# A change to a kernel

A Trainium2 kernel in raw Bass. Each change is traced through the code before it is run; then its result is given, and at the end why.

## The inputs

From the reference program:

~~~python
D_MODEL = 1024
BATCH = 1
SEQ = 128
DEPTH = 2
DEC_BATCH = 1
DEC_SEQ = 512
PAST_LEN = 128
GRID_W = 64
HEAD_DIM = 64
NA_HEADS = 8
NA_WIDTH = NA_HEADS * HEAD_DIM
FNET_GROUPS = 4
FNET_GROUP_DIM = 128
FNET_WIDTH = FNET_GROUPS * FNET_GROUP_DIM
WIN_ROWS = 8
WIN_COLS = 16
D_FF = 2816
N_SUB = 3
N_MOD = 3 * N_SUB
IN_WIDTH = 3 * NA_WIDTH + FNET_WIDTH + 2 * D_MODEL
Q_BLOCK = 128
ATTN_SCALE = HEAD_DIM ** -0.5
ALPHA = (2 * DEPTH) ** 0.25
BETA = (8 * DEPTH) ** -0.25
LN_EPS = 1e-5
NEG_INF = -1e30
kernel_name = 'hybrid_fnet_natten_macaron_deepnorm_step'
_drawn_inputs = setup_inputs
def setup_inputs(seed: int = 0) -> dict:
    key = jax.random.key(seed)
    ks = jax.random.split(key, 20)
    nrm = lambda k_, shape, s: jax.random.normal(k_, shape, jnp.float32) * s
    return {
        'x_prompt': nrm(ks[0], (BATCH, SEQ, D_MODEL), 1.0),
        'x_sample': nrm(ks[1], (DEC_BATCH, DEC_SEQ, D_MODEL), 1.0),
        'cache_k': nrm(ks[2], (DEC_BATCH, DEPTH, NA_HEADS, PAST_LEN, HEAD_DIM), 1.0),
        'cache_v': nrm(ks[3], (DEC_BATCH, DEPTH, NA_HEADS, PAST_LEN, HEAD_DIM), 1.0),
        'c': nrm(ks[4], (DEC_BATCH, D_MODEL), 1.0),
        'c_ctx': nrm(ks[5], (D_MODEL,), 1.0),
        'w_ada': nrm(ks[6], (DEPTH, D_MODEL, N_MOD * D_MODEL), 0.5 * D_MODEL ** -0.5),
        'b_ada': nrm(ks[7], (DEPTH, N_MOD * D_MODEL), 0.01),
        'ln_g': 1.0 + nrm(ks[8], (DEPTH, N_SUB, D_MODEL), 0.01),
        'ln_b': nrm(ks[9], (DEPTH, N_SUB, D_MODEL), 0.01),
        'w_ff1_up': nrm(ks[10], (DEPTH, D_MODEL, 2 * D_FF), D_MODEL ** -0.5),
        'w_ff1_down': nrm(ks[11], (DEPTH, D_FF, D_MODEL), BETA * D_FF ** -0.5),
        'w_in': nrm(ks[12], (DEPTH, D_MODEL, IN_WIDTH), D_MODEL ** -0.5),
        'rpb': nrm(ks[13], (DEPTH, NA_HEADS, 2 * WIN_ROWS - 1, 2 * WIN_COLS - 1), 0.02),
        'w_fourier': nrm(ks[14], (DEPTH, FNET_WIDTH, D_MODEL), BETA * FNET_WIDTH ** -0.5),
        'w_na_out': nrm(ks[15], (DEPTH, NA_WIDTH, D_MODEL), BETA * NA_WIDTH ** -0.5),
        'w_out': nrm(ks[16], (DEPTH, D_MODEL, D_MODEL), BETA * D_MODEL ** -0.5),
        'w_ff2_up': nrm(ks[17], (DEPTH, D_MODEL, 2 * D_FF), D_MODEL ** -0.5),
        'w_ff2_down': nrm(ks[18], (DEPTH, D_FF, D_MODEL), BETA * D_FF ** -0.5),
    }
def setup_inputs(seed=0):
    import zlib
    import numpy as np
    out = dict(_drawn_inputs(seed))
    spreads = {}
    factors = {'cache_k': 8.0, 'cache_v': 8.0, 'b_ada': 4.264, 'rpb': 8.0, 'w_na_out': 3.68}
    for name, (base, spread) in spreads.items():
        noise = np.random.default_rng([zlib.crc32(name.encode()), seed]).standard_normal(out[name].shape)
        drawn = base * np.exp(spread * noise) if base else spread * noise
        out[name] = __import__('jax').numpy.asarray(drawn.astype(out[name].dtype))
    for name, factor in factors.items():
        out[name] = (out[name] * factor).astype(out[name].dtype)
    return out
~~~

## The kernel

This version passes the check below. Parts that the changes do not touch are left out, as marked.

~~~python
import numpy as np
from contextlib import ExitStack
import concourse.bass as bass
import concourse.mybir as mybir
F32 = mybir.dt.float32
F32R = mybir.dt.float32r
BF16 = mybir.dt.bfloat16
ALU = mybir.AluOpType
ACT = mybir.ActivationFunctionType
AX_X = mybir.AxisListType.X
P = 128
D = 1024
KD = D // P
DEPTH = 2
LAT, CTX = 512, 128
T = LAT + CTX
HT = T // 2
# ... lines 18 to 20 left out
GRID_W, ROWS = 64, LAT // 64
WIN = 16
# ... lines 23 to 28 left out
QTILE = 16
# ... lines 30 to 38 left out
ADA_SUB = 3 * KD
TILES = 92
# ... lines 41 to 43 left out
SEVEN = 16
# ... lines 45 to 53 left out
class Count:
    def __init__(self, sem, per_layer, first=0):
        self.sem, self.per_layer, self.first = sem, per_layer, first
        self.base, self.n = first, 0
    def at(self, back=0):
        return self.base + (self.n - back)
    def next(self, k=1):
        self.n += k
        return self.at()
# ... lines 63 to 71 left out
    for (c, base, n), (_, s) in zip(kept, steps):
        c.base, c.n = base, n + trips * s
def check_counts(counts):
    for c in counts:
        assert c.at() == c.first + DEPTH * c.per_layer, (c.sem, c.at(), c.first, c.per_layer)
def build(nc, a):
    ctx = ExitStack()
    with ctx:
        def sb(name, shape, dt=F32):
            return ctx.enter_context(nc.sbuf_tensor(name, shape, dt))
        def sem(name):
            return ctx.enter_context(nc.semaphore(name))
# ... lines 84 to 88 left out
        w_raw = sb("w_raw", [P, 2, 16, P])
        w_hi = sb("w_hi", [P, 2, 16, P], F32R)
        w_lo = sb("w_lo", [P, 2, 16, P], F32R)
# ... lines 92 to 110 left out
        def at(name, off, shape, dt=F32):
            size = 4 * int(np.prod(shape[1:]))
            assert off + size <= zone_bytes, (name, off + size)
            return nc.alloc_sbuf_tensor_at(name, shape, dt, offset=z0 + off)
# ... lines 115 to 128 left out
        def spare(name, hi, lo):
            return at(name + "_hi", hi, [P, 16, P], F32R), at(name + "_lo", lo, [P, 16, P], F32R)
        spare_f = spare("spare_f", 5120, 13312)
# ... lines 132 to 148 left out
        spare_h = spare("spare_h", 61440, 81920)
        spare_v = spare("spare_v", 66048, 76288)
        spare_g = (at("spare_g_hi", 21504, [P, 16, P], F32R), None)
        u_rows = nc.alloc_sbuf_tensor_at("u_rows", [P, 2 * KD, T], F32R, offset=u0)
        def kept_block(w, j):
            hi, lo = w
# ... lines 155 to 160 left out
        spare_o = [spare("spare_o0", 0, 8192), spare("spare_o1", 16384, 24576)]
# ... lines 162 to 196 left out
        def bank(u, b, lo, hi, p0=0, p1=P):
# ... lines 198 to 204 left out
        def turned(i, lo, hi):
            return psum[:, 2 + i % 2, lo:hi]
# ... lines 207 to 220 left out
        s_cst = sem("const_loaded")
        s_gath = sem("bias_gathered")
# ... lines 223 to 228 stand in the diff
        s_ada0 = [sem(f"first_ada_loaded{k}") for k in range(KD)]
        s_craw = [sem(f"c_loaded{v}") for v in range(2)]
# ... lines 231 to 243 left out
        s_dve = sem("vector_step")
# ... lines 245 to 269 left out
        s_kv = sem("kv_stored")
        s_out = sem("y_stored")
        s_wsum = sem("weight_sum_ready")
# ... lines 273 to 283 left out
        def pe_met():
            nc.tensor.sem_inc(s_stands["pe"], 1)
        def act_met():
            nc.scalar.sem_inc(s_stands["act"], 1)
        def dve_met():
            nc.vector.sem_inc(s_stands["dve"], 1)
        s_stands = {e: sem("wait_taken_" + e) for e in ("pe", "act", "dve")}
        block = ctx.enter_context(nc.Block())
        def make(which, **other):
            per = dict(PER_LAYER)
            sems = dict(
# ... lines 295 to 301 stand in the diff
            return {k: Count(sems[k], per[k], first.get(k, 0)) for k in which}
        @block.sync
        def _(sp):
            def chunks_of(k):
                for j in range(2):
                    if k < ON_PE:
                        sp.dma_start(first_row[2 * k + j], a["ada_first"][j * ON_PE + k]).then_inc(s_ada0[k], 16)
                    else:
                        sp.dma_start(first_w[2 * k + j], a["ada"][j * KD + k]).then_inc(s_ada0[k], 16)
# ... lines 311 to 314 left out
            def first_tile(s):
                sp.dma_start(w_raw[:, s, :, :], a["wstream"][s]).then_inc(s_wload[s], 16)
# ... lines 317 to 335 left out
            for t in range(2, 20):
                sp.wait_ge(s_wsplit, t - 1)
                sp.dma_start(w_raw[:, t % 2, :, :], a["wstream"][t]).then_inc(s_wload[t % 2], 16)
# ... lines 339 to 343 left out
            with sp.Fori(10, DEPTH * TILES // 2) as j:
                for s in range(2):
                    sp.wait_ge(s_wsplit, j * 2 + (s - 1))
                    sp.dma_start(w_raw[:, s, :, :], a["wstream"][j * 2 + s]).then_inc(s_wload[s], 16)
            for h in range(2):
                for k in range(KD):
                    cols = slice(h * HT, (h + 1) * HT)
# ... lines 351 to 356 stand in the diff
            tile, use = C["tile"], C["use"]
            slot = [0]
            def products(out, left, right, first, last):
                (lh, ll), (rh, rl) = left, right
                pe.matmul(out, lh, rh, start=first, stop=False)
                pe.matmul(out, lh, rl, start=False, stop=False)
                return pe.matmul(out, ll, rh, start=False, stop=last)
            def take(spare=None):
                pe.wait_ge(s_wsplit, tile.at())
                tile.next()
                if spare is not None:
                    return spare
                slot[0] ^= 1
                return w_hi[:, slot[0] ^ 1, :, :], w_lo[:, slot[0] ^ 1, :, :]
            def started(mm, tiles=1):
                mm.then_inc(s_wstart, tiles)
            class Tiles:
                def __init__(self):
                    self.left = 0
                def block(self, n=1):
# ... lines 377 to 549 left out
            def seven_products(i):
# ... lines 551 to 555 left out
                for _ in range(2):
# ... lines 557 to 561 left out
                    for j, (out, mv, start, copied) in enumerate(order):
                        if copied:
                            pe.wait_ge(s_snap, C["snap"].at(-copied))
                        if j < 6:
                            pe.wait_ge(s_opsplit, C["opsplit"].next())
                        else:
                            pe.wait_ge(s_wsplit, tile.at())
                            tile.next()
                        hi, lo = operand(w_hi, j, slot[0]), operand(w_lo, j, slot[0])
# ... lines 571 to 582 left out
            def ffn(pending):
                if pending:
                    first_up()
                else:
                    opening()
                for group, size in enumerate(GROUPS):
                    def up(i):
                        tiles = Tiles()
                        for m in range(2):
                            pair = tiles.block(16)
                            for h in range(2):
                                u = next_use()
                                for b in range(2):
                                    for k in range(KD):
                                        wh, wl = [w[:, b * KD + k, :] for w in pair]
                                        rh, rl = half(Uh, Ul, h)(k)
                                        out = bank(u, b, 0, HT)
                                        m1 = pe.matmul(out, wh, rh, start=(k == 0), stop=False)
                                        tiles.started(m1)
                                        pe.matmul(out, wh, rl, start=False, stop=False)
                                        mm = pe.matmul(out, wl, rh, start=False, stop=(k == KD - 1))
                                filled(mm)
                    if group == 0:
                        pairs((size - EARLY) // 2, 2, 4, up)
                    else:
                        if group == 1:
                            pe.wait_ge(s_tlow, C["tlow"].next(4))
                        start = use_no[0]
                        over(pe, size // 2, [(tile, 2), (use, 4), (C["prod"], 14), (C["opsplit"], 12), (C["snap"], 8)],
                             seven_products, pe_met)
                        use_no[0] = start + 2 * size
                    made = C["h"].at()
                    C["h"].next(2 * size)
                    def hidden_ready(k):
                        pe.wait_ge(s_h, made + max(2 * EARLY if group == 0 else 2, 2 * (k + 1)))
                    if group < 2:
                        if size == 8:
                            pairs(2, 2, 4, lambda i: down(8, Hh, Hl, 0, 4, Tiles(), hidden_ready))
                        else:
                            down(size, Hh, Hl, 0, KD, Tiles(), hidden_ready)
                down_halves(size, Hh, Hl, lambda h, k: hidden_ready(k), [spare_f, spare_g])
            def attention(hh):
                def pair_evacuated(p):
                    back = next(b for b in range(4) if (use_no[0] - 1 - b) % 4 == p)
                    pe.wait_ge(s_free, use.at(back))
# ... lines 628 to 764 left out
            def mixing(first):
# ... lines 766 to 839 left out
                down_halves(KD, Mh, Ml, merged_ready, spare_o)
            pe.sem_inc(s_wstart, 1)
            for l in range(DEPTH):
                ffn(l > 0)
                mixing(l == 0)
                ffn(True)
# ... lines 846 to 849 left out
            check_counts(C.values())
        @block.scalar
        def _(act):
# ... lines 853 to 859 stand in the diff
                    C["wraw"].next(16)
                act.wait_ge(s_wload[r], C["wraw"].at())
# ... lines 862 to 871 stand in the diff
                if j == 0:
                    r = raw_slot[0]
                    raw_slot[0] ^= 1
                    op_raw[0] = r
                    if r == 0:
                        C["wraw"].next(16)
                    act.wait_ge(s_wload[r], C["wraw"].at())
                    C["whi"].next()
                if OPERANDS[j][0] == "sum":
                    act.wait_ge(s_wsum, C["wsum"].next())
                act.activation(two_rows(operand(w_hi, j, w_slot[0])), operand_source(op_raw[0], j), ACT.Copy)\
                    .then_inc(s_ophi if j < 6 else s_whi, 1)
            def first_operands():
                act.wait_ge(s_wstart, C["whi"].at(-1))
                for j in range(4):
                    round_operand(j)
            def other_operands():
                act.wait_ge(s_wstart, C["whi"].at(-1))
                for j in range(4, 7):
                    round_operand(j)
            def copy_product(n, bank_):
                act.activation(snaps[:, n, :], bank_, ACT.Copy).then_inc(s_snap, 1)
                C["snap"].next()
            def seven_products(at, prepare):
# ... lines 896 to 900 left out
                act.wait_ge(s_add, C["add"].at(1))
# ... lines 902 to 907 left out
                act.wait_ge(s_add, C["add"].at())
# ... lines 909 to 940 left out
            def round_token_sums(k):
                act.wait_ge(s_tsum, C["tsum"].next(6))
                act.activation(token_split(Th, k), snaps[:, :, :], ACT.Copy).then_inc(s_thi, 1)
# ... lines 944 to 962 left out
            def load_ada(chunk, s):
                act.dma_start(ada_w[:, s, :], a["ada"][chunk]).then_inc(s_aload[s], 16)
            def ada_pair():
                for s in (1, 0):
# ... lines 967 to 969 left out
                    act.wait_ge(s_adone, c)
# ... lines 971 to 986 left out
            def finish(l, s, h, between=None):
                for k in range(KD):
# ... lines 989 to 998 left out
                    act.activation(X[:, k, h * HT:(h + 1) * HT], X[:, k, h * HT:(h + 1) * HT], ACT.Identity,
                                   bias=lnb[:, col:col + 1], scale=lng[:, col:col + 1]).then_inc(s_y, 1)
# ... lines 1001 to 1005 left out
            def last_products(l, s, spares, more, late):
                round_tile()
                act.wait_ge(s_free, use.at())
                for i, spare in enumerate(spares):
                    round_tile(1 + i, spare)
                for _ in range(late):
                    ada_pair()
                skip(KD // 2 + 1)
                squares(0)
                deviation(use_no[0], 0)
                if more:
                    round_tile(len(spares))
                act.wait_ge(s_mods, C["mods"].next())
                finish(l, s, 0, {0: [lambda: round_tile(len(spares))]} if more else None)
                skip(KD // 2 - 1)
# ... lines 1021 to 1049 left out
            def opening():
                def first_input(h, k):
# ... lines 1052 to 1057 left out
                    for lo, hi, v in SEGS[h]:
                        q = act.activation(u32_opening(h, k)[:, lo - h * HT:hi - h * HT], X[:, k, lo:hi],
                                           ACT.Identity, bias=mods[0][:, v, k:k + 1],
                                           scale=mods[0][:, v, KD + k:KD + k + 1])
                    q.then_inc(s_u32, 1)
                    act.wait_ge(s_u32, i + 1)
                    act.activation(Uh[:, k, h * HT:(h + 1) * HT], u32_opening(h, k), ACT.Copy).then_inc(s_fu, 1)
# ... lines 1065 to 1070 left out
                def condition(v):
                    act.wait_ge(s_craw[v], 16)
# ... lines 1073 to 1088 stand in the diff
                gate_half()
                ada_pair()
                for _ in range(3):
                    gate_half()
                ada_pair()
            def ffn(l, s):
                if l or s:
                    first_up(l, s)
                else:
                    opening()
                for group, size in enumerate(GROUPS):
                    if group == 0:
                        round_tile()
                        gate_half()
                        ada_pair()
                        gate_half()
                        round_token_sums(0)
                        round_tile()
                        gate_half()
                        round_token_sums(1)
                        gate_half()
                    else:
                        seven_run(size)
                    if group == 0:
                        down_tiles_of_six()
                        skip(KD)
                    if group == 1:
                        down_tiles(DOWN_PAIRS)
                        skip(KD)
                last_products(l, s, [spare_f, spare_g], not (s and l == DEPTH - 1), LATE_PAIRS)
            def attention():
                for n in range(STEPS + 1):
                    if n < STEPS:
                        for i in units(n):
                            w = width(i)
                            act.wait_ge(s_max, C["max"].next())
                            act.activation(pr[:, i % 4, 0:w], pr[:, i % 4, 0:w], ACT.Exp, bias=stat[:, i % 8, 0:1],
                                           scale=-1.0, accum_out=stat[:, i % 8, 2:3]).then_inc(s_exp, 1)
                            C["exp"].next()
                    if n >= 1:
                        for b in units(n - 1):
# ... lines 1130 to 1133 left out
                            act.activation(PT[:, b % 4, 0:w], turned(b, 0, w), ACT.Copy).then_inc(s_ptc, 1)
# ... lines 1135 to 1157 left out
            def store_context(l, hh):
                act.wait_ge(s_free, use.at())
                act.dma_start(a["new_k"][l * 2 + hh], kT[:, :, LAT:T]).then_inc(s_kv, 16)
                act.dma_start(a["new_v"][l * 2 + hh], V[:, 7, :]).then_inc(s_kv, 16)
                C["kv"].next(32)
            def mixing(l):
# ... lines 1164 to 1191 left out
                def gates(i):
                    for pair in range(2):
# ... lines 1194 to 1208 left out
                        round_tile()
                        skip(4)
                start = use_no[0]
                over(act, 2, [(use, 16), (C["full"], 16), (C["func"], 8), (C["mrg"], 8), (C["ada"], 8),
                              (C["wraw"], 48), (C["whi"], 6)], gates, act_met)
                use_no[0] = start + 32
                last_products(l, 1, spare_o, True, 0)
            for l in range(DEPTH):
                ffn(l, 0)
                mixing(l)
                ffn(l, 2)
            squares(1)
            deviation(use_no[0], 1)
            finish(DEPTH - 1, 2, 1)
            check_counts(C.values())
            act.wait_ge(s_kv, DEPTH * PER_LAYER["kv"])
            act.wait_ge(s_aload[0], (DEPTH * 3 * ADA_SUB // 2 + 1) * 16)
        @block.vector
        def _(dve):
            C = make("use full func h mods u32 u mean sum sq sqsum added std xc xn att kv max sc exp of fill fev pt o mix mrg ada dve whi ophi opsplit wsum prod snap late add hsum hhi tsum thi tlow".split())
# ... lines 1229 to 1234 stand in the diff
                if spare is None:
                    hi, lo = w_hi[:, w_slot[0], :, :], w_lo[:, w_slot[0], :, :]
                    w_slot[0] ^= 1
                elif spare[1] is not None:
                    hi, lo = [w[:, :, :] for w in spare]
                dve.wait_ge(s_whi, C["whi"].next())
                if spare is not None and spare[1] is None:
                    lo = u_rows[:, :, HT:HT + 256].rearrange("p (a b) n -> p a b n", a=2)[:, :, 0:4, :]
                    dve.tensor_tensor(lo, in_rows(w_raw[:, r, :, :]), in_rows(spare[0][:, :, :]).bitcast(F32),
                                      ALU.subtract).then_inc(s_wsplit, 1)
                else:
                    dve.tensor_tensor(lo, w_raw[:, r, :, :], hi.bitcast(F32), ALU.subtract).then_inc(s_wsplit, 1)
            op_raw = [0]
            def low_operand(j):
                if j == 0:
                    op_raw[0] = raw_slot[0]
                    raw_slot[0] ^= 1
                if j < 6:
                    dve.wait_ge(s_ophi, C["ophi"].next())
                    C["opsplit"].next()
                else:
                    dve.wait_ge(s_whi, C["whi"].next())
                dve.tensor_tensor(two_rows(operand(w_lo, j, w_slot[0])), operand_source(op_raw[0], j),
                                  two_rows(operand(w_hi, j, w_slot[0])).bitcast(F32), ALU.subtract)\
                    .then_inc(s_opsplit if j < 6 else s_wsplit, 1)
            def weight_sums():
                r = op_raw[0]
                dve.wait_ge(s_opsplit, C["opsplit"].at())
                mark(dve.tensor_tensor(part_sum(0), part(r, 2), part(r, 3), ALU.add), "wsum")
                dve.wait_ge(s_wsum, C["wsum"].at())
                mark(dve.tensor_tensor(part_sum(1), part_sum(0), part(r, 0), ALU.subtract), "wsum")
                mark(dve.tensor_tensor(part_sum(2), part(r, 0), part(r, 2), ALU.subtract), "wsum")
                dve.wait_ge(s_wsum, C["wsum"].at(1))
                mark(dve.tensor_tensor(part_sum(3), part(r, 1), part_sum(1), ALU.subtract), "wsum")
            def first_operands():
# ... lines 1270 to 1273 left out
            def token_sums(k):
                h11, l11, h21, l21 = [x[:, k + k0, 0:HT].bitcast(F32) for k0 in (0, 4) for x in (Uh, Ul)]
                u12, u22 = u32_of(1, k), u32_of(1, k + 4)
                t1, t2, t3, t4 = [snaps[:, j, :] for j in range(4)]
                def done(out, a, b, op, after=None):
                    if after is not None:
                        dve.wait_ge(s_tsum, after)
                    mark(dve.tensor_tensor(out, a, b, op), "tsum")
                    return C["tsum"].at()
                dve.wait_ge(s_u, C["u"].at())
                if C["tlow"].at():
                    dve.wait_ge(s_tlow, C["tlow"].at())
                n1 = done(t1, u12, h11, ALU.subtract)
                done(t3, u22, u12, ALU.subtract)
                n1 = done(t1, t1, l11, ALU.subtract, n1)
                n2 = done(t2, u22, t1, ALU.subtract, n1)
                n4 = done(t4, h21, t2, ALU.subtract, n2)
                done(t4, t4, l21, ALU.add, n4)
# ... lines 1292 to 1296 left out
            def link(i):
                i.then_inc(s_dve, 1)
                dve.wait_ge(s_dve, C["dve"].next())
# ... lines 1300 to 1306 left out
            def ada_pair(target, where, loaded, at=None):
                for s in range(2):
# ... lines 1309 to 1313 left out
                    i.then_inc(s_adone, 1)
                    C["ada"].next()
                    dve.wait_ge(s_adone, C["ada"].at())
# ... lines 1317 to 1364 left out
            def centre(u, h):
# ... lines 1366 to 1370 left out
                def add(k):
# ... lines 1372 to 1381 left out
                for k in range(KD):
                    centred(k)
                    if k >= 2:
                        add(k - 1)
                add(KD - 1)
            def normalise(h, between=None, last=False):
# ... lines 1388 to 1396 left out
                for k in range(KD):
                    if k + ahead < KD:
                        normed(k + ahead)
                    if last:
# ... lines 1401 to 1404 left out
                    for step in (between or {}).get(k, ()):
                        step()
# ... lines 1407 to 1417 stand in the diff
                        finish_mods(mods[nxt], next_q, l * (3 * KD) + s * KD)
                centre(use_no[0] + 1, 0)
# ... lines 1420 to 1426 stand in the diff
                for n in range(count):
                    if n % 2 == 0:
                        lows[n // 2]()
                    if n < len(ada):
                        ada[n]()
                    residual(m, n_of(n))
            def residual(m, n):
# ... lines 1434 to 1436 left out
                    for h in range(2):
                        for lo, hi, v in SEGS[h]:
                            x = X[:, bass.ds(n, 1), lo:hi].rearrange("p a n -> p (a n)")
                            g = m[:, v, bass.ds(n + 2 * KD, 1)]
                            i = dve.scalar_tensor_tensor(x, bank(u, h, lo - h * HT, hi - h * HT), g, x,
                                                         ALU.mult, ALU.add)
                    free(i)
# ... lines 1444 to 1450 stand in the diff
                        first[n]()
                    residual(m, n)
                    if n in (2, 4):
                        split_token_sums(1 + n // 2)
# ... lines 1455 to 1461 stand in the diff
                C["full"].next()
                free(dve.tensor_tensor(hf[:, b, :], sg[:, b, :], bank(use_no[0], 0, 0, HT), ALU.mult))
# ... lines 1464 to 1480 left out
            def seven_products(at, operands):
                y, z = bank(use_no[0], 1, 0, HT), bank(use_no[0] + 1, 0, 0, HT)
                if operands:
                    first_operands()
# ... lines 1485 to 1487 left out
                mark(dve.tensor_tensor(hf[:, 0, :], snaps[:, 0, :], z, ALU.add), "add")
                dve.wait_ge(s_snap, C["snap"].at(-4))
                mark(dve.tensor_tensor(snaps[:, 3, :], snaps[:, 3, :], snaps[:, 1, :], ALU.add), "late")
                if operands:
# ... lines 1492 to 1498 stand in the diff
                hidden_product(1)
                hidden_product(0)
# ... lines 1501 to 1504 left out
                dve.sem_inc(s_free, 2)
# ... lines 1506 to 1509 left out
            def seven_run(size):
                for j in range(4, 7):
                    low_operand(j)
# ... lines 1513 to 1520 stand in the diff
                    hidden(b, m, 0)
                normalise(1, {5: [lambda: evacuate(2, 0)]})
# ... lines 1523 to 1529 stand in the diff
                chunks(2)(0)
            def opening(chunks):
                def first_mod(k):
                    dve.wait_ge(s_fsum, k + 1)
                    for j in range(2):
                        i = dve.tensor_scalar(mods[0][:, :, j * KD + k], first_mods(k)[:, 2 * j:2 * j + 2],
                                              (bada[:, k:k + 1], lnm[:, 0, 0, k:k + 1])[j], None, ALU.add)
# ... lines 1537 to 1545 left out
                dve.tensor_scalar(lnm[:, 0, 0, :], bada[:, KD:2 * KD], 1.0, None, ALU.add).then_inc(s_init, 1)
# ... lines 1547 to 1563 left out
                low_tile()
# ... lines 1565 to 1567 left out
                low_tile()
# ... lines 1569 to 1579 left out
                dve.sem_inc(s_adone, 1)
                low_tile(spare_f)
                evacuate(0, 0)
                evacuate(1, 0)
                evacuate(0, 1)
# ... lines 1585 to 1591 stand in the diff
                evacuate(3, 1)
                chunks(2)(0)
# ... lines 1594 to 1600 left out
                n = (DEPTH * 3 - 1) * KD
# ... lines 1602 to 1605 left out
            def ffn(l, s):
                nxt = (s + 1) % 3
                base = C["ada"].n - l * (3 * ADA_SUB)
                def chunks(first):
                    target, col = (mods[s], 2 * KD + first) if first < KD else (mods[nxt], first - KD)
                    return lambda i: ada_pair(target, i * 2 + col, loads(l, base + first, i))
                if l or s:
                    first_up(chunks)
                else:
                    opening(chunks)
                chunk = [EARLY]
                def next_pair():
                    chunks(chunk[0])(0)
                    chunk[0] += 2
                for group, size in enumerate(GROUPS):
# ... lines 1621 to 1633 stand in the diff
                        split_token_sums(1)
                    else:
                        seven_run(size)
                    if group == 0:
                        down_of_six(mods[s], next_pair, lambda: finish_gate(
                            mods[s], l * (3 * ADA_SUB) + (s * ADA_SUB + 2 * KD), 0.5))
                    if group == 1:
                        down_loop(mods[s], next_pair, DOWN_PAIRS)
                last_products(l, s, l * (3 * ADA_SUB) + (s + 1) * ADA_SUB, [spare_f, spare_g], not (s and l == DEPTH - 1),
                              (0, 5), [next_pair] * LATE_PAIRS)
                assert chunk[0] == 3 * KD
            def loads(l, chunk, i):
                return (l * (3 * ADA_SUB) + (i * 2 + (chunk + 2))) * 8
            def attention(hh):
                recip_at, bias_at = {}, {}
                for n in range(STEPS + 2):
                    if n < STEPS:
                        for i in units(n):
# ... lines 1652 to 1657 left out
                            if j < QB:
                                g, slot = bias_of(h, j)
                                dve.wait_ge(s_dve, bias_at[g])
# ... lines 1661 to 1665 left out
                    if 1 <= n <= STEPS:
                        for b in units(n - 1):
                            dve.wait_ge(s_exp, C["exp"].next())
                            dve.reciprocal(stat[:, b % 8, 3:4], stat[:, b % 8, 2:3]).then_inc(s_dve, 1)
                            recip_at[b] = C["dve"].next()
                    if n in BIAS_STEP:
# ... lines 1672 to 1674 left out
                        for h in (2 * p, 2 * p + 1):
                            g = G[:, h, :, BIAS_OFF[kind]:BIAS_OFF[kind] + WCOLS].rearrange("p r t -> p t r")
                            slot = 2 * (BIAS_STEP[n] % 2) + h % 2
                            dve.tensor_tensor(bm[:, slot, 0:256].rearrange("p (t r) -> p t r", r=ROWS),
                                              mask[:, kind, :].rearrange("p (t r) -> p t r", r=ROWS), g,
                                              ALU.subtract).then_inc(s_dve, 1)
                            bias_at[BIAS_STEP[n]] = C["dve"].next()
                    if n >= 2:
                        for b in units(n - 2):
                            h, j = UNIT[b]
                            dve.wait_ge(s_dve, recip_at[b])
                            dve.wait_ge(s_o, C["o"].next())
                            col = (4 * hh + h) * HD
# ... lines 1688 to 1694 stand in the diff
                dve.wait_ge(s_fill, C["fill"].next())
                if f < 5:
                    i = split_from(piece_out(f, 256), Fh[:, f, :], Fl[:, f, :])
                elif f in (5, 6):
                    i = split_from(piece_out(f, LAT), PWh[:, f - 5, :], PWl[:, f - 5, :])
                elif f in (7, 8):
                    i = mirrored(y32[:, 2 * hh + (f - 7), :], piece_out(f, HALFW), piece_out(f, LAT)[:, HALFW:LAT],
                                 odd[:, f % 2, :])
                elif f == 9:
# ... lines 1704 to 1709 left out
            def split_from(src, hi, lo):
                link(dve.tensor_copy(hi, src))
                return dve.tensor_tensor(lo, src, hi.bitcast(F32), ALU.subtract)
            def mirrored(y, even, odd, temp):
                link(dve.tensor_copy(temp, odd))
                dve.tensor_tensor(y[:, 8:260], even[:, 4:HALFW], temp[:, 4:HALFW], ALU.add)
                dve.tensor_tensor(y[:, 511:259:-1], even[:, 4:HALFW], temp[:, 4:HALFW], ALU.subtract)
                dve.tensor_tensor(y[:, 1:4], even[:, 1:4], temp[:, 1:4], ALU.add)
                dve.tensor_tensor(y[:, 7:4:-1], even[:, 1:4], temp[:, 1:4], ALU.subtract)
                return dve.tensor_copy(y[:, 0:1], even[:, 0:1])
            def rows(dst, h, scale):
                dve.wait_ge(s_full, C["full"].next())
                for b in range(2):
                    i = dve.tensor_scalar(dst[:, b, h * HT:(h + 1) * HT], bank(use_no[0], b, 0, HT), scale, None,
                                          ALU.mult)
                free(i)
            def value(t):
                dve.wait_ge(s_full, C["full"].next())
                if t < 4:
# ... lines 1729 to 1735 stand in the diff
                centre(use_no[0], 1)
# ... lines 1737 to 1751 stand in the diff
                            for h in range(2):
                                i = dve.tensor_scalar(dst[:, m % 2, h * HT:(h + 1) * HT], bank(u, h, 0, HT),
                                                      -ATTN_SCALE if m < 2 else 1.0, None, ALU.mult)
                            free(i)
# ... lines 1756 to 1762 stand in the diff
                for c in range(4):
                    u = use_no[0]
# ... lines 1765 to 1769 left out
                base = C["ada"].n - l * (3 * ADA_SUB)
                def gates(i):
# ... lines 1772 to 1778 stand in the diff
                            dve.sem_inc(s_free, 1)
                            use.next()
                            use_no[0] += 1
# ... lines 1782 to 1788 stand in the diff
                                s = sig[:, m * 2 + h, :, :]
                                dve.wait_ge(s_full, C["full"].next())
# ... lines 1791 to 1793 left out
                                mh, ml = [x[:, bass.ds(i * 4 + (pair * 2 + m), 1), h * HT:(h + 1) * HT]
                                          .rearrange("p a n -> p (a n)") for x in (Mh, Ml)]
                                link(dve.tensor_tensor(s[:, 0, :], s[:, 0, :], s[:, 1, :], ALU.add))
# ... lines 1797 to 1799 left out
                over(dve, 2, [(use, 16), (C["full"], 16), (C["func"], 8), (C["mrg"], 8), (C["ada"], 8),
                              (C["dve"], 16 + 12), (C["whi"], 6)], gates, dve_met)
                use_no[0] = start + 32
                finish_gate(mods[1], l * (3 * ADA_SUB) + (ADA_SUB + 2 * KD), 1.0)
                last_products(l, 1, l * (3 * ADA_SUB) + 2 * ADA_SUB, spare_o, True, (0, 5))
            dve.drain().then_inc(s_free, 4)
            dve.sem_inc(s_add, 1)
            dve.sem_inc(s_mrg, 4)
            dve.memset(ones[:, :], 1.0 / D)
            dve.memset(epsc[:, :], LN_EPS).then_inc(s_init, 1)
            for l in range(DEPTH):
                ffn(l, 0)
                mixing(l)
                ffn(l, 2)
            centre(use_no[0], 1)
            normalise(1, last=True)
            C["dve"].next(2 * KD)
            check_counts(C.values())
NORMS = 3 * 2 * KD
UNITS = HEADS * (QB + 1)
PER_LAYER = dict(
# ... lines 1821 to 1827 stand in the diff
def weight_stream(w):
    deg = 2 * np.pi / LAT
# ... lines 1830 to 1837 left out
    def ffn(up, dn):
        first = 0
        for size in GROUPS:
            for m in range(first, first + size):
                blocks([block(up, k, c) for c in (m, FF // P + m) for k in range(KD)])
            blocks([block(dn, k, n) for n in range(KD) for k in range(first, first + size)])
            first += size
    def columns(wi, lo):
        tiles.append(wi[:, lo:lo + 256].reshape(KD, P, 256).transpose(1, 0, 2).reshape(P, 16, P))
    for l in range(DEPTH):
        ffn(w["w_ff1_up"][l], w["w_ff1_down"][l])
# ... lines 1849 to 1864 left out
def window_masks():
    out = np.zeros((P, 3, WCOLS, ROWS), np.float32)
    for kind, j in ((0, 0), (1, 1), (2, 3)):
        for c in range(QTILE):
            first = min(max(QTILE * j + c - WIN // 2, 0), GRID_W - WIN)
# ... lines 1870 to 1877 left out
def arrays_of(x):
# ... lines 1879 to 1882 left out
    ada = x["w_ada"].transpose(0, 2, 1).reshape(DEPTH * 3 * ADA_SUB, P, D)
# ... lines 1884 to 1886 left out
    return {
# ... lines 1888 to 1895 left out
        "lnb": np.ascontiguousarray(x["ln_b"].reshape(DEPTH * 3 * KD, P).T),
        "rpb": np.pad(x["rpb"].reshape(DEPTH * HEADS, 2 * ROWS - 1, 2 * WIN - 1), ((0, 0), (0, 0), (16, 17))),
# ... lines 1898 to 1900 left out
def program(nc, arrays):
# ... lines 1902 to 1904 left out
    a["gath"] = nc.dram_tensor("gath", (DEPTH * HEADS, P, ROWS, TW), F32, kind="Internal").ap()
    a["gath_lh"] = a["gath"].rearrange("(q h) p r t -> q p h r t", h=4)
    build(nc, a)
def outputs_of(r):
# ... lines 1909 to 1911 left out
    nk = np.asarray(r["new_k"]).reshape(DEPTH, 2, 2, HD, 2, P).transpose(0, 1, 4, 2, 5, 3)
    nv = np.asarray(r["new_v"]).reshape(DEPTH, 2, P, 4, HD).transpose(0, 1, 3, 2, 4)
    shape = (1, DEPTH, HEADS, P, HD)
    return tuple(np.ascontiguousarray(v) for v in (y_p, y_s, nk.reshape(shape), nv.reshape(shape)))
def kernel(**inputs):
    import concourse.bacc as _bacc
# ... lines 1918 to 1924 stand in the diff
~~~

## The check

Each version is built for the chip and then run in the instruction-level simulator with its race detector on. The run must end, and the outputs must be finite and agree with the reference within bounds. A version can fail by a data race, a semaphore race, a deadlock, NaN or inf, wrong values, a read of memory that it has not written, or a refusal by the build. The simulator fills memory that was never written with NaN and refuses most reads of bytes that still belong to an earlier tile.

## Change 1, to the kernel above

~~~diff
--- before.py
+++ after.py
@@ -223,6 +223,7 @@
         s_wload = [sem(f"w_loaded{s}") for s in range(2)]
         s_whi = sem("w_hi_done")
         s_wsplit = sem("w_split")
+        s_wlow = sem("w_low_added")
         s_wstart = sem("w_tile_started")
         s_aload = [sem(f"ada_loaded{s}") for s in range(2)]
         s_adone = sem("ada_chunk_done")
@@ -295,7 +296,7 @@
                 tile=s_wstart, use=s_free, full=s_full, func=s_func, h=s_h, mods=s_mods, u32=s_u32,
                 sum=s_sum, added=s_added, sqsum=s_sqsum, var=s_var, std=s_std, u=s_u, mean=s_mean, xc=s_xc, sq=s_sq, xn=s_xn, y=s_y, att=s_att, max=s_max,
                 sc=s_sc, exp=s_exp, of=s_of, fill=s_fill, fev=s_fev, pt=s_pt, ptc=s_ptc, o=s_o, mix=s_mix, mrg=s_mrg,
-                kv=s_kv, ada=s_adone, dve=s_dve, wraw=s_wload[0], whi=s_whi, wsum=s_wsum,
+                kv=s_kv, ada=s_adone, dve=s_dve, wraw=s_wload[0], whi=s_whi, wlow=s_wlow, wsum=s_wsum,
                 ophi=s_ophi, opsplit=s_opsplit, prod=s_prod, snap=s_snap, late=s_late, add=s_add, hsum=s_hsum, hhi=s_hhi,
                 tsum=s_tsum, thi=s_thi, tlow=s_tlow)
             first = dict(use=4, tile=1, ada=1, u=2 * KD, u32=2 * KD, mrg=4, add=1) | other
@@ -351,6 +352,59 @@
                     sp.wait_ge(s_y, DEPTH * PER_LAYER["y"] - 2 * KD + (h * KD + k + 1))
                     sp.dma_start(a["yT"][k][:, cols], X[:, k, cols]).then_inc(s_out, 16)
             sp.wait_ge(s_out, 16 * 2 * KD)
+        @block.gpsimd
+        def _(pool):
+            C = make(["whi", "wlow"])
+            raw_slot, w_slot = [0], [0]
+            def add_low(spare=None):
+                r = raw_slot[0]
+                raw_slot[0] ^= 1
+                if spare is None:
+                    lo = w_lo[:, w_slot[0], :, :]
+                    w_slot[0] ^= 1
+                else:
+                    lo = spare[1][:, :, :]
+                pool.wait_ge(s_whi, C["whi"].next())
+                pool.dma_start(lo.bitcast(F32), w_raw[:, r, :, :], accum_op=ALU.add).then_inc(s_wlow, 16)
+                pool.wait_ge(s_wlow, C["wlow"].next(16))
+                pool.sem_inc(s_wsplit, 1)
+            def split_elsewhere(n):
+                raw_slot[0] ^= n % 2
+                C["whi"].next(n)
+            def last_products(spares, more):
+                add_low()
+                for spare in spares:
+                    if spare[1] is None:
+                        split_elsewhere(1)
+                    else:
+                        add_low(spare)
+                if more:
+                    add_low()
+                    add_low()
+            def ffn(first, last):
+                if first:
+                    split_elsewhere(4)
+                else:
+                    add_low(spare_f)
+                    add_low(spare_h)
+                for _ in range(5):
+                    add_low()
+                split_elsewhere(8)
+                for _ in range(4):
+                    add_low()
+                split_elsewhere(8)
+                add_low()
+                last_products([spare_f, spare_g], not last)
+            def mixing():
+                add_low(spare_v)
+                for _ in range(1 + 2 + 3 + 2 + 12):
+                    add_low()
+                last_products(spare_o, True)
+            for l in range(DEPTH):
+                ffn(l == 0, False)
+                mixing()
+                ffn(False, l == DEPTH - 1)
+            check_counts(C.values())
         @block.tensor
         def _(pe):
             C = make("tile use full h u mean sum sqsum var att sc max exp pt ptc o of fill fev mix mrg opsplit prod snap tlow".split(), u=0)
@@ -853,7 +907,7 @@
             C = make("use full func mods u32 u xc sq added var std xn y att max exp pt ptc o mrg ada kv wraw whi wsum prod snap late add hsum tsum".split())
             use = C["use"]
             w_slot, raw_slot = [0], [0]
-            def round_tile(back=0, spare=None):
+            def round_tile(back=0, spare=None, on_vector=False):
                 r = raw_slot[0]
                 raw_slot[0] ^= 1
                 if r == 0:
@@ -862,10 +916,14 @@
                 C["whi"].next()
                 act.wait_ge(s_wstart, C["whi"].at(back))
                 if spare is None:
-                    hi = w_hi[:, w_slot[0], :, :]
+                    hi, lo = w_hi[:, w_slot[0], :, :], w_lo[:, w_slot[0], :, :]
                     w_slot[0] ^= 1
+                elif spare[1] is not None:
+                    hi, lo = [w[:, :, :] for w in spare]
                 else:
-                    hi = spare[0][:, :, :]
+                    hi, on_vector = spare[0][:, :, :], True
+                if not on_vector:
+                    act.activation(lo, w_raw[:, r, :, :], ACT.Copy, scale=-1.0)
                 act.activation(hi, w_raw[:, r, :, :], ACT.Copy).then_inc(s_whi, 1)
             op_raw = [0]
             def round_operand(j):
@@ -1073,16 +1131,16 @@
                     act.activation(csilu[:, v, :], csilu[:, v, :], ACT.Silu).then_inc(s_csilu, 1)
                 condition(0)
                 condition(1)
-                round_tile()
-                round_tile(1)
+                round_tile(on_vector=True)
+                round_tile(1, on_vector=True)
                 for k in range(KD):
                     for h in range(2):
                         first_input(h, k)
                     if k == KD - 2:
-                        round_tile(2, spare_f)
+                        round_tile(2, spare_f, on_vector=True)
                 for _ in range(3):
                     gate_half()
-                round_tile(2, spare_h)
+                round_tile(2, spare_h, on_vector=True)
                 load_ada(FIRST_ADA, 0)
                 gate_half()
                 round_tile(1)
@@ -1229,6 +1287,13 @@
             use = C["use"]
             use_no = [0]
             w_slot, raw_slot = [0], [0]
+            def low_on_pool(spare=None):
+                if spare is not None and spare[1] is None:
+                    low_tile(spare)
+                    return
+                raw_slot[0] ^= 1
+                w_slot[0] ^= spare is None
+                C["whi"].next()
             def low_tile(spare=None):
                 r = raw_slot[0]
                 raw_slot[0] ^= 1
@@ -1407,11 +1472,11 @@
             def last_products(l, s, next_q, spares, more, places, late=()):
                 nxt = (s + 1) % 3
                 dve.wait_ge(s_free, use.at())
-                low_tile()
+                low_on_pool()
                 for pair in range(KD // 2):
                     add_pair(mods[s], 0, pair)
                     if pair < len(spares):
-                        low_tile(spares[pair])
+                        low_on_pool(spares[pair])
                     if 2 - len(late) <= pair < 2:
                         late[pair - 2]()
                     if pair == 2:
@@ -1420,7 +1485,7 @@
                 add_pair(mods[s], 1, 0)
                 between = {k: [lambda pair=pair: add_pair(mods[s], 1, pair)] for pair, k in zip((1, 2), places)}
                 if more:
-                    between[0] = [low_tile] + between[0] + [low_tile]
+                    between[0] = [low_on_pool] + between[0] + [low_on_pool]
                 normalise(0, between, not more)
                 add_pair(mods[s], 1, 3)
             def down(m, n_of, count, ada, lows):
@@ -1444,7 +1509,7 @@
             def down_of_six(m, next_pair, finish):
                 next_pair()
                 finish()
-                first = {1: low_tile, 2: lambda: token_sums(2), 3: low_tile, 4: lambda: token_sums(3),
+                first = {1: low_on_pool, 2: lambda: token_sums(2), 3: low_on_pool, 4: lambda: token_sums(3),
                          5: first_operands, 7: next_pair}
                 for n in range(KD):
                     if n in first:
@@ -1455,7 +1520,7 @@
             def down_loop(m, ada, counts):
                 for i in range(2):
                     down(m, lambda n: i * 4 + n, 4, [ada] * counts[i],
-                         (low_tile, low_tile if i == 0 else first_operands))
+                         (low_on_pool, low_on_pool if i == 0 else first_operands))
             def product():
                 b = use_no[0] % 2
                 dve.wait_ge(s_func, C["func"].next())
@@ -1492,7 +1557,7 @@
                     low_operand(4)
                     low_operand(5)
                 else:
-                    low_tile()
+                    low_on_pool()
                 dve.wait_ge(s_prod, C["prod"].at(-6))
                 mark(dve.tensor_tensor(hf[:, 1, :], snaps[:, 2, :], y, ALU.add), "add")
                 dve.wait_ge(s_add, C["add"].at())
@@ -1513,8 +1578,8 @@
                 for e in range(size):
                     seven_products(e, e < size - 1)
             def first_up(chunks):
-                low_tile(spare_f)
-                low_tile(spare_h)
+                low_on_pool(spare_f)
+                low_on_pool(spare_h)
                 made = [product() for _ in range(2)]
                 centre(use_no[0], 1)
                 for m, b in enumerate(made):
@@ -1523,7 +1588,7 @@
                 evacuate(3, 0)
                 evacuate(0, 1)
                 evacuate(1, 1)
-                low_tile()
+                low_on_pool()
                 chunks(0)(0)
                 evacuate(2, 1)
                 evacuate(3, 1)
@@ -1585,7 +1650,7 @@
                 low_tile(spare_h)
                 evacuate(1, 1)
                 evacuate(2, 0)
-                low_tile()
+                low_on_pool()
                 chunks(0)(0)
                 evacuate(2, 1)
                 evacuate(3, 0)
@@ -1621,13 +1686,13 @@
                     done = EARLY * (group == 0)
                     if group == 0:
                         dve.wait_ge(s_wstart, l * TILES + (TILES - 33) * (s == 2) + EARLY + 2)
-                        low_tile()
+                        low_on_pool()
                         evacuate(done, 0)
                         next_pair()
                         token_sums(0)
                         evacuate(done, 1)
                         split_token_sums(0)
-                        low_tile()
+                        low_on_pool()
                         evacuate(done + 1, 0)
                         token_sums(1)
                         evacuate(done + 1, 1)
@@ -1688,7 +1753,7 @@
                             mark(dve.tensor_scalar(Otok[:, j, col:col + HD], head_out(b), stat[:, b % 8, 3:4], None,
                                                    ALU.mult), "of")
                     if n in (2, 7):
-                        low_tile()
+                        low_on_pool()
                 C["pt"].next(4)
                 use_no[0] += -use_no[0] % 4
             def store_piece(hh, f):
@@ -1729,7 +1794,7 @@
                     dve.wait_ge(s_func, C["func"].next())
                 free(dve.tensor_copy(V[:, t if t < 4 else 7, :], bank(use_no[0], 0, 0, 256)))
             def mixing(l):
-                low_tile(spare_v)
+                low_on_pool(spare_v)
                 link(dve.memset(bm[:, :, 256:384], 0.0))
                 for m, dst in enumerate((qT, kT)):
                     rows(dst, 0, -ATTN_SCALE if m == 0 else 1.0)
@@ -1737,15 +1802,15 @@
                 normalise(1, {3: [lambda: value(0)], 5: [lambda: value(1)]})
                 for m, dst in enumerate((qT, kT)):
                     rows(dst, 1, -ATTN_SCALE if m == 0 else 1.0)
-                low_tile()
+                low_on_pool()
                 for t in range(2, 5):
                     value(t)
                 for hh in range(2):
                     if hh == 1:
-                        low_tile()
+                        low_on_pool()
                         for m in range(4):
                             if m == 2:
-                                low_tile()
+                                low_on_pool()
                             u = use_no[0]
                             dve.wait_ge(s_full, C["full"].next())
                             dst = qT if m < 2 else kT
@@ -1756,7 +1821,7 @@
                             ada_pair(mods[1], 2 * KD + 2 * m, loads(l, C["ada"].n - l * (3 * ADA_SUB), 0))
                         for t in range(5):
                             if t == 1:
-                                low_tile()
+                                low_on_pool()
                             value(t)
                     attention(hh)
                     dve.wait_ge(s_kv, C["kv"].next(32))
@@ -1772,7 +1837,7 @@
                     for pair in range(2):
                         for e in range(4):
                             if e % 2 == 0:
-                                low_tile()
+                                low_on_pool()
                             dve.wait_ge(s_func, C["func"].next())
                             C["full"].next()
                             dve.wait_ge(s_free, use.at())
@@ -1782,7 +1847,7 @@
                             if e % 2 == 0:
                                 c = pair * 4 + e
                                 ada_pair(mods[2], i * 8 + c, loads(l, base + c, i * 4))
-                        low_tile()
+                        low_on_pool()
                         for m in range(2):
                             for h in range(2):
                                 u = use_no[0]
@@ -1821,7 +1886,7 @@
     tile=TILES, use=USES, full=USES - 6 - 4 * SEVEN, func=112, h=88, mods=3, u32=NORMS, u=NORMS, mean=6, sum=6, sqsum=6,
     added=6 * (KD - 2), var=6, std=6, xc=NORMS, sq=NORMS, xn=NORMS, y=NORMS, att=96, sc=UNITS, max=UNITS, exp=UNITS,
     pt=UNITS, ptc=UNITS, o=UNITS, of=UNITS, fill=2 * PIECES, fev=2 * PIECES, mix=1, mrg=2 * KD, kv=64,
-    ada=3 * ADA_SUB, dve=359, wraw=8 * TILES, whi=TILES, wsum=8 * SEVEN, ophi=12 * SEVEN, opsplit=12 * SEVEN,
+    ada=3 * ADA_SUB, dve=359, wraw=8 * TILES, wlow=16 * (TILES - 2 * SEVEN - 4), whi=TILES, wsum=8 * SEVEN, ophi=12 * SEVEN, opsplit=12 * SEVEN,
     prod=14 * SEVEN, snap=8 * SEVEN, late=2 * SEVEN, hsum=4 * SEVEN, hhi=4 * SEVEN, add=4 * SEVEN, tsum=48, thi=8, tlow=8)
 def block(w, k, m):
     return w[k * P:(k + 1) * P, m * P:(m + 1) * P]
@@ -1918,7 +1983,7 @@
     from concourse.bass_utils import run_bass_kernel_spmd as _run
     arrays = arrays_of({n: np.asarray(v) for n, v in inputs.items()})
     arrays = {n: np.ascontiguousarray(v) for n, v in arrays.items()}
-    nc = _bacc.Bacc("TRN2", target_bir_lowering=False, num_devices=1, dynamic_dma_scratch_size=64)
+    nc = _bacc.Bacc("TRN2", target_bir_lowering=False, num_devices=1, dynamic_dma_scratch_size=512)
     program(nc, arrays)
     r = _run(nc, [{"in_" + n: v for n, v in arrays.items()}], core_ids=[0])
     return outputs_of(r.results[0])
~~~

### Trace

1. The hunks in order.
   - New semaphore `s_wlow`, added to `make` as `wlow`.
   - A new Pool stream. `add_low` toggles `raw_slot` and `w_slot`, waits `s_whi`, issues an accumulating DMA `w_raw` -> `lo`, waits 16 on `s_wlow`, then does `pool.sem_inc(s_wsplit, 1)`.
   - ACT `round_tile` first writes `lo = -raw` as F32R, then `hi`, except where `on_vector`.
   - The four opening tiles (two slots, `spare_f`, `spare_h`) get `on_vector=True`.
   - Vector gets `low_on_pool`, which only counts; most `low_tile` calls become it. `spare_g` and the four opening tiles stay on Vector.
   - `PER_LAYER` gains `wlow=16 * (TILES - 2 * SEVEN - 4)`; the DMA scratch goes from 64 to 512.

2. Do the Pool counts close? `ffn(True, False)`: elsewhere 4+8+8+1 = 21, adds 5+4+1 plus 4 in `last_products` = 14, 35 tiles. A later ffn that is not last: 2+10+4 = 16 adds and 17 elsewhere, 33. Mixing: 1+20+1+2+2 = 26 adds. Last ffn: 14 adds, 17 elsewhere, 31. Totals are 35+26+33 = 94 and 33+26+31 = 90, so 184 = 2*92 for `whi`. Adds are 14+26+16 = 56 and 16+26+14 = 56, and 92-32-4 = 56, so `wlow` ends at 2*896 = 1792. `check_counts` holds.

3. Do the slots agree? After four opening tiles both toggles are back at 0: two slot tiles for `w_slot`, four tiles for `raw_slot`. A run of eight products leaves `raw_slot` even and never toggles `w_slot` in `round_operand`. `split_elsewhere(1)` flips the raw slot for `spare_g`, as Vector's `low_tile(spare)` does. The slots agree.

4. Is the arithmetic right? ACT writes round(-raw), the negative of `hi` under symmetric rounding; the DMA adds raw, giving raw - hi. The sum is written through `lo.bitcast(F32)`, so it is not rounded to F32R by an engine before the matmul reads it. Whether the builder objects is not shown, and the Trainium skill does not say. An accumulating DMA issued from GpSimd is the path the Trainium skill's DMA page requires, and SBUF to SBUF is in reach. The destination names each element once.

5. Does the DMA see ACT's `lo`? The `lo` activation carries no increment, but the `hi` activation behind it on ACT does. The Trainium skill's PSUM page calls the ScalarE queue strict FIFO; that is issue order, and whether the later increment covers the earlier write is not spelled out there. Nothing here shows a failure, so this stays a smaller risk. Pool waits the whole 16 on `s_wlow`, with one DMA in flight, so that wait is unambiguous.

6. Who now increments `s_wsplit`? Formerly only Vector, in its program order, so a value n meant tiles 1..n. Now Pool and Vector both do. PE waits `pe.wait_ge(s_wsplit, tile.at())` with `tile` starting at 1, and SP waits `s_wsplit >= t - 1`. Both need increments in tile order. The question is whether each hand-over between the engines is ordered.

7. Ordinary tile n with back=0: `act.wait_ge(s_wstart, C["whi"].at(back))` asks for n. PE's initial `pe.sem_inc(s_wstart, 1)` makes that "tile n-1 started", and PE starts n-1, unless it is a product tile, only after its `s_wsplit` wait. So at back=0 tile n's split follows tile n-1's where n-1 is not a product tile. Tiles with back 1 or 2 lose this.

8. Opening hand-over, tile 4 to tile 5. Tile 4 is `round_tile(2, spare_h, on_vector=True)`, split by Vector's `low_tile(spare_h)`. Tile 5 is `round_tile(1)`, split by Pool. Its ACT wait is `s_wstart >= 4`, which means tile 3 started, not tile 4. Its raw load is t=4 in SP, waiting `s_wsplit >= 3`: tiles 1 to 3 split. Pool then waits only `s_whi >= 5`. ACT's `whi` 5 follows its own `whi` 4 but not Vector's subtract of tile 4.

9. Can Pool reach its increment before Vector's for tile 4? Vector does `low_tile(spare_f)`, `evacuate(0, 0)`, `evacuate(1, 0)`, `evacuate(0, 1)`, then reaches `low_tile(spare_h)` near there. Pool has no wait on any Vector signal: after `split_elsewhere(4)` it only waits `whi` 5. So `s_wsplit` = 4 may come from Pool's tile 5 while `spare_h` low is unwritten, and PE's wait for 4 passes on it. Could the two `gate_half` calls on ACT between the tiles order it? They wait on gate results of PE and Vector; their bodies are left out. They could tie ACT to early evacuations, but the printed lines show no wait on tile 4's split.

10. A second hand-over, each ffn's `last_products`. The last group has size 8: 64 blocks, four tiles: A (from the last `seven_products`), B (`low_on_pool()`), `spare_f` on Pool, `spare_g` on Vector. ACT rounds the spares with `round_tile(1 + i, spare)`, so `spare_g` has back=2 and needs only A started. SP loads `spare_g`'s raw after B's split. Vector runs `add_pair` 0, nothing for `spare_f`, `add_pair` 1, then `low_tile(spare_g)`.

11. Does `add_pair` 1 close it? The stream lays blocks n by n with eight k each, so one tile is one pair of outputs: pair 1 is tile B. PE needs `spare_f` only for pair 2. So Vector's increment for `spare_g` is not behind Pool's for `spare_f`. PE's wait for `spare_f` can be met by Vector's increment while Pool's DMA is still running. The body of `down_halves` is left out, but the tile layout gives this reading.

12. The other hand-overs. In `down_of_six`, Vector's operand 6 comes after `residual(m, 7)`, which waits for PE's use of the last Pool tile; this is ordered. Mixing is all on Pool.

13. Other risks. ACT writes spare lows earlier than Vector did; in `last_products`, `act.wait_ge(s_free, use.at())` precedes the spares, but aliasing elsewhere cannot be settled because zone lines are left out. Scratch growth is 448 bytes if per partition; the total cannot be formed. No deadlock cycle is seen: Pool waits only ACT and its own DMA.

14. Weighing: `s_wsplit` has two producers with no order between them at tile 4/5 and at `spare_f`/`spare_g`, while PE and SP count on tile order. The race is structural, present whatever the timing, and first met in the opening. A data race on the lows would follow from the same cause. The forecast is a semaphore race; builder refusal over F32R is the main alternative.

Verdict before the run: it fails with a semaphore race (chance of passing: 15 in 100).

### Result

The version failed with a semaphore race.

~~~text
SemaphoreRace: Pool (I-383) increments semaphore 113:w_split from 4 to 5 and is not ordered after SP (I-171)'s wait for it >= 4, which can be met by DVE (I-19217) (incremented it to 4) and also by this update: on hardware the wait may pass after either.
~~~

## Trying a fix

Steps 8 and 9 found it: DVE's increment to 4 is tile 4's split, Pool's 4 to 5 is tile 5's, and SP's wait for 4 guards load t=5. Increments must follow tile order, so each hand-over needs a wait, step 10's `spare_g` included.

~~~diff
--- before.py
+++ after.py
@@ -368,4 +368,5 @@
                 pool.dma_start(lo.bitcast(F32), w_raw[:, r, :, :], accum_op=ALU.add).then_inc(s_wlow, 16)
                 pool.wait_ge(s_wlow, C["wlow"].next(16))
+                pool.wait_ge(s_wsplit, C["whi"].at(1))
                 pool.sem_inc(s_wsplit, 1)
             def split_elsewhere(n):
@@ -1305,4 +1306,5 @@
                 dve.wait_ge(s_whi, C["whi"].next())
                 if spare is not None and spare[1] is None:
+                    dve.wait_ge(s_wsplit, C["whi"].at(1))
                     lo = u_rows[:, :, HT:HT + 256].rearrange("p (a b) n -> p a b n", a=2)[:, :, 0:4, :]
                     dve.tensor_tensor(lo, in_rows(w_raw[:, r, :, :]), in_rows(spare[0][:, :, :]).bitcast(F32),
~~~

On both engines `whi` counts tiles, so `at(1)` is the preceding tile's split and every hand-over becomes ordered; operand 6 already follows the last Pool tile through `residual`. The waits look back only, and neither engine needs a later tile for an earlier split, so a deadlock is unlikely. No count changes. The main risk is a hidden data race: ACT now writes spare lows earlier, over zone lines left out. Chance of passing: 60 in 100.

The patched version passed the check.

The run confirms the hand-over at tiles 4 and 5 and passes every other one; it was not run on a chip. Not each hand-over needs a wait of its own, as the paragraph before the patch says: where the code already orders the two splits, none is needed. The patch cures the fault and keeps Pool's accumulating DMAs. It gives up the overlap of Vector's `spare_g` subtract with Pool's `spare_f` split. Pool's wait could also stand before `pool.dma_start`, at the cost of more overlap. The Vector hunk was not tested alone, so its need is not proven.

## Why change 1 failed

A wait for at least n may pass after any increment that brings the count to n. Where, as on `s_wsplit`, every increment adds 1, a later increment is safe only when it is ordered after the wait or after the increments that the wait counted; the message states the case where it is ordered after neither. Before the change Vector alone raised `s_wsplit`, in its program order, so the count n stood for tiles 1 to n.

By the code, a chip could be harmed: SP may overwrite raw data before Vector's subtract reads it, and PE may use an unwritten `spare_h` low (not run).

The trace in hindsight. Steps 8 and 9 decided it, and they hold on the order of the two splits. Step 9 worked the harm through PE's wait; the message names SP's, which step 6 had listed as `s_wsplit >= t - 1`. One detail of step 9 is false: a single `gate_half()`, not two, stands on ACT between `round_tile(2, spare_h, on_vector=True)` and `round_tile(1)`. Its doubt is settled: that call did not order the pair.

The counts of step 2 recompute to 184 and 1792. Step 12's list is incomplete: among others, the tile after `spare_g`, `round_tile(len(spares))`, goes from Vector back to Pool. ACT's `squares(0)` before it may already order it after Vector's `spare_g` split, but that body is left out; the added Pool wait covers it either way.

Steps 10 and 11 rest partly on the left-out `down_halves`; the patched version guards that `spare_f`/`spare_g` hand-over, and no run tested it alone. The pass of the patched version settles the F32R operands, the scratch and ACT's `lo` for the check.

To carry over. When a change gives a counting semaphore a second incrementing engine, check at every hand-over between the two that the later item's increment is ordered after the earlier one's, or after each wait that the earlier one was meant to meet, because a wait for n cannot tell whose increments it counted.
